# A change to a kernel

A Trainium2 kernel in Tile for eight cores. Each change is traced through the code before it is run; then its result is given, and at the end why.

## The inputs

From the reference program:

~~~python
D_MODEL = 1024
BATCH = 1
SEQ = 512
DEPTH = 1
CTX_LEN = 256
GRID_W = 64
CHUNK = 64
EPS = 1e-6
RET_HEADS = 4
RET_DK = 256
RET_DV = 512
RET_QK = RET_HEADS * RET_DK
RET_V = RET_HEADS * RET_DV
ROPE_THETA = 10000.0
ROPE_FREQS = RET_DK // 4
SSD_INNER = 2 * D_MODEL
SSD_HEADDIM = 64
SSD_HEADS = SSD_INNER // SSD_HEADDIM
SSD_GROUPS = 8
SSD_HPG = SSD_HEADS // SSD_GROUPS
SSD_STATE = 128
SSD_BC = SSD_GROUPS * SSD_STATE
SSD_CONV_W = 5
SSD_CONV_DIM = SSD_INNER + 2 * SSD_BC
SSD_NORM_GROUP = SSD_INNER // SSD_GROUPS
N_BRANCH = 2
IN_SIZES = (RET_QK, RET_QK, RET_V, RET_V, SSD_INNER, SSD_CONV_DIM, 2 * SSD_HEADS, N_BRANCH * D_MODEL)
IN_OFFSETS = tuple(int(o) for o in np.cumsum(IN_SIZES)[:-1])
IN_DIM = int(sum(IN_SIZES))
kernel_name = 'hybrid_retention_ssd_dit_layer'
_first_inputs = setup_float32
~~~

The reference program's inputs, by name, type and shape, before any split over the cores:

~~~text
x: bfloat16 [1, 512, 1024]
c: bfloat16 [1, 1024]
ctx: bfloat16 [1, 256, 1024]
c_ctx: bfloat16 [1024]
w_mod: bfloat16 [1, 1024, 3072]
b_mod: bfloat16 [1, 3072]
norm_pre_w: bfloat16 [1, 1024]
norm_post_w: bfloat16 [1, 1024]
w_in: bfloat16 [1, 1024, 14400]
ret_decay: bfloat16 [1, 2, 4]
ret_gn_w: bfloat16 [1, 2048]
ssd_conv_w: bfloat16 [1, 5, 4096]
ssd_conv_b: bfloat16 [1, 4096]
ssd_dt_bias: bfloat16 [1, 2, 32]
ssd_a_log: bfloat16 [1, 2, 32]
ssd_D: bfloat16 [1, 32]
ssd_norm_w: bfloat16 [1, 2048]
w_ret_o: bfloat16 [1, 2048, 1024]
w_ssd_o: bfloat16 [1, 2048, 1024]
w_out: bfloat16 [1, 1024, 1024]
~~~

## The kernel

This version passes the check below. Lines that stand in the diff are not repeated here, as marked.

~~~python
import numpy as np
import ml_dtypes
import concourse.bass as bass
import concourse.tile as tile
from concourse import mybir
from concourse.kernels.custom_comms.mesh import (
    tile_mesh_allgather_device,
    tile_mesh_alltoall_device,
)
A8 = ("core_a", "core_b", "hbm")
GROUPS = [list(range(8))]
BF = mybir.dt.bfloat16
F32 = mybir.dt.float32
AF = mybir.ActivationFunctionType
ALU = mybir.AluOpType
# ... lines 16 to 23 stand in the diff
        "ssd_a_log": (None, None, A8),
        "ssd_D": (None, A8),
        "ssd_norm_w": (None, A8),
    }
def rope_tables():
    t = np.arange(512)
    inv = 10000.0 ** (-np.arange(64, dtype=np.float64) / 64)
    ang = np.concatenate(
        [np.outer(inv, t // 64), np.outer(inv, t % 64)], axis=0
    )
    return np.concatenate([np.cos(ang), np.sin(ang)], axis=1).astype(ml_dtypes.bfloat16)
def kernel(tc, ins, outs):
    nc = tc.nc
    V, S, G, T, SP = nc.vector, nc.scalar, nc.gpsimd, nc.tensor, nc.sync
    out = outs[0]
    rope_dram = nc.inline_tensor(rope_tables(), name="rope_table")
    pid = nc.partition_id()
    head = pid // 2
    with tc.sbuf_pool(name="sb", bufs=1) as sb, tc.psum_pool(
        name="ps", bufs=1
    ) as pp:
        def sbt(shape, dt, name, bufs=1, tag=None):
            return sb.tile(shape, dt, name=name, tag=tag or name, bufs=bufs)
        def pst(name, dt=F32, cols=512):
            return pp.tile([128, cols], dt, name=name, tag="pj", bufs=5)
        def psx(name, dt=F32, cols=512):
            return pp.tile([128, cols], dt, name=name, tag="px", bufs=3)
        loads = {}
        def gate(load, *after):
# ... lines 53 to 81 stand in the diff
        mlt = sbt([128, 128], F32, "mlt")
# ... lines 83 to 88 stand in the diff
        ident = sbt([128, 128], BF, "ident")
# ... lines 90 to 95 stand in the diff
        sel(mle, ALU.is_ge, -1)
        mgtb = sbt([128, 128], BF, "mgtb")
        mltb = sbt([128, 128], BF, "mltb")
        mleb = sbt([128, 128], BF, "mleb")
        mgeb = sbt([128, 128], BF, "mgeb")
        for o, i in ((mgtb, mgt), (mltb, mlt), (mleb, mle), (mgeb, mge)):
            V.tensor_copy(o[:], i[:])
        half = sbt([128, 128], F32, "half")
        G.memset(half[:], 0.0)
# ... lines 105 to 201 stand in the diff
        V.tensor_copy(cwx[:, 384:512], cwb[:, bass.ds(pid * 128 + 3072, 128)])
        pr2 = psx("pr2", BF, 64)
        for ct in range(4):
            T.transpose(pr2[:, 6 * ct : 6 * ct + 6], cwx[:, 128 * ct : 128 * ct + 128], ident[0:6, 0:6])
        v2 = sbt([128, 4, 6], F32, "v2")
        V.tensor_copy(v2[:].rearrange("p a b -> p (a b)"), pr2[:, 0:24])
        dgw = sbt([128, 20, 128], BF, "dgw", tag="xw")
        for ct in range(4):
            G.tensor_tensor(dgw[:, 5 * ct : 5 * ct + 5, :], ident[:].unsqueeze(1).to_broadcast([128, 5, 128]), v2[:, ct, 0:5].unsqueeze(2).to_broadcast([128, 5, 128]), ALU.mult)
        bcf = sbt([128, 22], F32, "bcf")
        V.tensor_copy(bcf[:], bcb[:])
        dgD = sbt([128, 4, 128], BF, "dgD")
        for h in range(4):
            V.tensor_scalar(dgD[:, h, :], ident[:], bcf[:, 16 + h : 17 + h], None, ALU.mult)
        negA = sbt([128, 8], F32, "negA")
        S.activation(negA[:], bcf[:, 8:16], AF.Exp)
        V.tensor_copy(wv[:, :, 256:260], wdt[:, :, bass.ds(pid * 4, 4)])
        V.tensor_copy(wv[:, :, 260:264], wdt[:, :, bass.ds(pid * 4 + 32, 4)])
        act = []
        for ct in range(4):
            raw = sbt([128, 516], BF, f"raw{ct}", 2, tag="raw")
            G.memset(raw[:, 0:2], 0.0)
            G.memset(raw[:, 514:516], 0.0)
            p = pst("pxl")
            for k in range(8):
                T.matmul(p[:], wx[:, k, 128 * ct : 128 * ct + 128], hl[:, k, :], start=(k == 0), stop=(k == 7))
            S.copy(raw[:, 2:514], p[:])
            nt = 512
            if ct < 3:
                rawc = sbt([128, 260], BF, f"rawc{ct}", 2, tag="rawc")
                G.memset(rawc[:, 0:2], 0.0)
                G.memset(rawc[:, 258:260], 0.0)
                pc = pst("pxc", F32, 256)
                for k in range(8):
                    T.matmul(pc[:], wx[:, k, 128 * ct : 128 * ct + 128], hc[:, k, :], start=(k == 0), stop=(k == 7))
                S.copy(rawc[:, 2:258], pc[:])
                nt = 768
            a = sbt([128, nt], BF, f"act{ct}")
            act.append(a)
            q = psx("pcv")
            for k in range(5):
                T.matmul(q[:], dgw[:, 5 * ct + k, :], raw[:, k : k + 512], start=(k == 0), stop=(k == 4))
            S.activation(a[:, nt - 512 : nt], q[:], AF.Silu, bias=v2[:, ct, 5:6])
            if ct < 3:
                q = psx("pcvc", F32, 256)
                for k in range(5):
                    T.matmul(q[:], dgw[:, 5 * ct + k, :], rawc[:, k : k + 256], start=(k == 0), stop=(k == 4))
                S.activation(a[:, 0:256], q[:], AF.Silu, bias=v2[:, ct, 5:6])
        xs0, xs1, bT, cT = act
        vt = sbt([128, 6, 256], BF, "vt")
        dtr = sbt([128, 6, 8], F32, "dtr")
        for t in range(6):
            p = pst("pv", F32, 264)
            for k in range(8):
                lh = hc[:, k, 128 * t : 128 * t + 128] if t < 2 else hl[:, k, 128 * (t - 2) : 128 * (t - 2) + 128]
                T.matmul(p[:], lh, wv[:, k, :], start=(k == 0), stop=(k == 7))
            S.copy(vt[:, t, :], p[:, 0:256])
            V.tensor_tensor(dtr[:, t, :], p[:, 256:264], bcf[:, 0:8], ALU.add)
        dtf = dtr[:].rearrange("p a b -> p (a b)")
        sp1 = sbt([128, 48], F32, "sp1")
        S.activation(sp1[:], dtf, AF.Abs)
        S.activation(sp1[:], sp1[:], AF.Exp, scale=-1.0)
        S.activation(sp1[:], sp1[:], AF.Ln, bias=1.0)
        dt = sbt([128, 6, 8], F32, "dt")
        V.scalar_tensor_tensor(dt[:].rearrange("p a b -> p (a b)"), dtf, 0.0, sp1[:], ALU.max, ALU.add)
        av = sbt([128, 6, 8], F32, "av")
        V.scalar_tensor_tensor(av[:], dt[:], -1.0, negA[:].unsqueeze(1).to_broadcast([128, 6, 8]), ALU.mult, ALU.mult)
        pcs = psx("pcs", F32, 144)
        T.matmul(pcs[:, 0:24], mgt[:], av[:, :, 0:4], start=True, stop=True)
        T.matmul(pcs[:, 24:48], mlt[:], av[:, :, 4:8], start=True, stop=True)
        T.matmul(pcs[:, 48:72], mle[:], av[:, :, 0:4], start=True, stop=True)
        T.matmul(pcs[:, 72:96], mge[:], av[:, :, 4:8], start=True, stop=True)
        T.matmul(pcs[:, 96:144], onesf[:], av[:].rearrange("p a b -> p (a b)"), start=True, stop=True)
        ee = sbt([128, 144], F32, "ee")
        S.activation(ee[:], pcs[:], AF.Exp)
        wfb = sbt([128, 6, 2, 4], F32, "wfb")
        eev = ee[:, 0:48].rearrange("p (d c h) -> p c d h", d=2, c=6)
        V.tensor_tensor(wfb[:], eev, dt[:].rearrange("p c (d h) -> p c d h", d=2), ALU.mult)
        eiv = ee[:, 48:96].rearrange("p (d c h) -> p c d h", d=2, c=6)
        etot = ee[:, 96:144].rearrange("p (c d h) -> p c d h", c=6, d=2)
        cos, sin = rope[:, 0:512], rope[:, 512:1024]
        def perm(w, nm):
# ... lines 284 to 290 stand in the diff
        perms = {}
        def qk_lat(w, nm):
            wview = perm(w, nm)
            raws = []
            for b in range(2):
                p = pst("pqk")
                for k in range(8):
                    T.matmul(p[:], wview[b][:, k, :], hl[:, k, :], start=(k == 0), stop=(k == 7))
                r = sbt([128, 512], BF, f"{nm}raw{b}", tag=f"qkraw{b}")
                S.copy(r[:], p[:])
                raws.append(r)
            res = []
            for b in range(2):
                o = sbt([128, 512], BF, f"{nm}rot{b}")
                t1 = sbt([128, 512], BF, "ropet", 2)
                t2 = sbt([128, 512], BF, "ropet", 2)
                V.tensor_tensor(t1[:], raws[b][:], cos, ALU.mult)
                V.tensor_tensor(t2[:], raws[1 - b][:], sin, ALU.mult)
                V.tensor_tensor(o[:], t1[:], t2[:], ALU.subtract if b == 0 else ALU.add)
                res.append(o)
            return res
        kl = qk_lat(wk, "k")
        kcx = []
        for b in range(2):
            p = pst("pkc", F32, 256)
            for k in range(8):
                T.matmul(p[:], perms["k"][b][:, k, :], hc[:, k, :], start=(k == 0), stop=(k == 7))
            r = sbt([128, 256], BF, f"kcx{b}")
            S.copy(r[:], p[:])
            kcx.append(r)
        ql = qk_lat(wq, "q")
        ui = sbt([128, 896], F32, "ui")
        G.iota(ui[:], pattern=[[1, 896]], base=-384, channel_multiplier=-1, allow_small_or_imprecise_dtypes=True)
        lg = sbt([128, 2], F32, "lg")
        l1 = sbt([128, 2], F32, "l1")
        S.activation(l1[:], bcf[:, 20:22], AF.Abs)
        S.activation(l1[:], l1[:], AF.Exp, scale=-1.0)
        S.activation(l1[:], l1[:], AF.Ln, bias=1.0)
        V.scalar_tensor_tensor(lg[:], bcf[:, 20:22], 0.0, l1[:], ALU.min, ALU.subtract)
        nlb = sbt([128, 1], F32, "nlb")
        V.tensor_scalar(nlb[:], lg[:, 1:2], -1.0, None, ALU.mult)
        lnq = -float(np.log(16.0))
        bfc = sbt([128, 3], F32, "bfc")
        V.memset(bfc[:, 2:3], lnq)
        V.tensor_scalar(bfc[:, 0:1], lg[:, 0:1], 256.0, lnq, ALU.mult, ALU.add)
        V.tensor_scalar(bfc[:, 1:2], lg[:, 1:2], 512.0, lnq, ALU.mult, ALU.add)
        tu = sbt([128, 896], F32, "tu")
        tb = sbt([128, 896], F32, "tb")
        V.tensor_scalar(tu[:], ui[:], 0.0, lg[:, 0:1], ALU.max, ALU.mult)
        V.tensor_scalar(tb[:], ui[:], 0.0, nlb[:, 0:1], ALU.min, ALU.mult)
        V.tensor_tensor(tu[:], tu[:], tb[:], ALU.add)
        dl = sbt([128, 896], BF, "dl")
        S.activation(dl[:], tu[:], AF.Exp, bias=bfc[:, 2:3])
        df = sbt([128, 640], F32, "df", tag="tu")
        db = sbt([128, 640], F32, "db", tag="tb")
        S.activation(df[:], ui[:, 256:896], AF.Exp, bias=bfc[:, 0:1], scale=lg[:, 0:1])
        S.activation(db[:], ui[:, 256:896], AF.Exp, bias=bfc[:, 1:2], scale=nlb[:, 0:1])
        dc = sbt([128, 640], BF, "dc")
        V.tensor_tensor(dc[:], df[:], db[:], ALU.add)
        pr = sbt([128, 6, 512], BF, "pr")
        for j in range(6):
            p = psx("psc")
            for b in range(2):
                lh = kcx[b][:, 128 * j : 128 * j + 128] if j < 2 else kl[b][:, 128 * (j - 2) : 128 * (j - 2) + 128]
                T.matmul(p[:], lh, ql[b][:], start=(b == 0), stop=(b == 1))
            if j < 2:
                o = 128 - 128 * j
                dec = dc[:, o : o + 512]
            else:
                o = 384 - 128 * (j - 2)
                dec = dl[:, o : o + 512]
            V.tensor_tensor(pr[:, j, :], p[:], dec, ALU.mult)
        xst = sbt([128, 6, 256], BF, "xst")
        bt = sbt([128, 6, 128], BF, "bt")
        for c in range(6):
            p = psx("ptr", BF, 384)
            T.transpose(p[:, 0:128], xs0[:, 128 * c : 128 * c + 128], ident[:])
            T.transpose(p[:, 128:256], xs1[:, 128 * c : 128 * c + 128], ident[:])
            T.transpose(p[:, 256:384], bT[:, 128 * c : 128 * c + 128], ident[:])
            S.copy(xst[:, c, :], p[:, 0:256])
            V.tensor_copy(bt[:, c, :], p[:, 256:384])
        xw = sbt([128, 6, 2, 256], BF, "xw")
        for c in range(6):
            V.tensor_tensor(
                xw[:, c].rearrange("p d (h e) -> p d h e", h=4),
                xst[:, c, :].rearrange("p (h e) -> p h e", h=4).unsqueeze(1).to_broadcast([128, 2, 4, 64]),
                wfb[:, c].unsqueeze(3).to_broadcast([128, 2, 4, 64]),
                ALU.mult,
            )
        st = sbt([128, 4, 2, 256], BF, "st")
        def contr(c, d):
            p = psx("pct", F32, 256)
            T.matmul(p[:], bt[:, c, :], xw[:, c, d, :], start=True, stop=True)
            return p
        def bch(c, d):
            return etot[:, c, d].unsqueeze(2).to_broadcast([128, 4, 64])
        def hv(ap):
            return ap.rearrange("p (h e) -> p h e", h=4)
        s0 = sbt([128, 2, 256], BF, "s0")
        for d in range(2):
            first, second = (0, 1) if d == 0 else (1, 0)
            p = contr(first, d)
            V.tensor_copy(s0[:, d, :], p[:])
            order = [2, 3, 4, 5] if d == 0 else [5, 4, 3, 2]
            prev = s0[:, d, :]
            steps = [second] + order[:3]
            for c, tgt in zip(steps, order):
                p = contr(c, d)
                tm = sbt([128, 256], BF, "stm", 4)
                V.tensor_tensor(hv(tm[:]), hv(prev), bch(c, d), ALU.mult)
                V.tensor_tensor(st[:, tgt - 2, d, :], tm[:], p[:], ALU.add)
                prev = st[:, tgt - 2, d, :]
        pS = psx("pS")
        for c in range(4):
            T.matmul(pS[:, 128 * c : 128 * c + 128], bT[:, 256 + 128 * c : 384 + 128 * c], cT[:, 128 * c : 128 * c + 128], start=True, stop=True)
        ssc = sbt([128, 4, 128], BF, "ssc")
        S.copy(ssc[:].rearrange("p c i -> p (c i)"), pS[:])
        ddt = sbt([128, 6, 4], F32, "ddt")
        V.tensor_tensor(ddt[:], dt[:, :, 0:4], dt[:, :, 4:8], ALU.subtract)
        pin = [sbt([128, 2, 4, 128], BF, f"pin{i}", tag=f"kperm{i}") for i in range(2)]
        for c in range(4):
            cc = c + 2
            rf = sbt([128, 4, 128], BF, "rf", 2)
            rb = sbt([128, 4, 128], BF, "rb", 2)
            G.tensor_tensor(rf[:], mleb[:].unsqueeze(1).to_broadcast([128, 4, 128]), av[:, cc, 0:4].unsqueeze(2).to_broadcast([128, 4, 128]), ALU.mult)
            G.tensor_tensor(rb[:], mgeb[:].unsqueeze(1).to_broadcast([128, 4, 128]), av[:, cc, 4:8].unsqueeze(2).to_broadcast([128, 4, 128]), ALU.mult)
            p = psx("pseg")
            T.matmul(p[:], mgtb[:], rf[:].rearrange("p h i -> p (h i)"), start=True, stop=False)
            T.matmul(p[:], mltb[:], rb[:].rearrange("p h i -> p (h i)"), start=False, stop=True)
            le = sbt([128, 4, 128], BF, "le", 2)
            S.activation(le[:].rearrange("p h i -> p (h i)"), p[:], AF.Exp)
            mm = sbt([128, 4, 128], BF, "mm", 2)
            for h in range(4):
# ... lines 424 to 429 stand in the diff
            for k in range(8):
                T.matmul(p[:], hl[:, k, 128 * t : 128 * t + 128], wzg[:, k, :], start=(k == 0), stop=(k == 7))
            S.activation(zg[:, t, :], p[:], AF.Silu)
        gsrc = sbt([128, 8, 2, 64], BF, "gsrc")
        grcv = sbt([128, 8, 128], BF, "grcv")
        for b in range(2):
            p = pst("pgt")
# ... lines 437 to 443 stand in the diff
            load(wro[i // 2][:, 2 * (i % 2) : 2 * (i % 2) + 2, :], wrov[:, 2 * i : 2 * i + 2, :])
        for i in range(4):
            load(wo[i // 2][:, 2 * (i % 2) : 2 * (i % 2) + 2, :], wov[:, 2 * i : 2 * i + 2, :])
        xres = sbt([128, 512], BF, "xres")
        for hf in range(2):
            load(xres[64 * hf : 64 * hf + 64, :], ins["x"][0][bass.ds(pid * 64, 64), 512 * hf : 512 * hf + 512])
        yz = sbt([128, 4, 256], BF, "yz", tag="tu")
        sq2 = sbt([128, 4], F32, "sq2")
        rs2 = sbt([128, 4], F32, "rs2")
        sj = sbt([128, 256], BF, "sj", 2)
        for c in range(4):
            p = psx("pin_")
            T.matmul(p[:], cT[:, 128 * c : 128 * c + 128], st[:, c].rearrange("p d f -> p (d f)"), start=True, stop=True)
            yi = sbt([128, 2, 256], BF, "yi", 2)
            V.tensor_tensor(
                yi[:].rearrange("p d (h e) -> p d h e", h=4),
                p[:].rearrange("p (d h e) -> p d h e", d=2, h=4),
                eiv[:, c + 2].unsqueeze(3).to_broadcast([128, 2, 4, 64]),
                ALU.mult,
            )
            py = psx("py", F32, 256)
            T.matmul(py[:], ident[:], yi[:, 0, :], start=True, stop=False)
            T.matmul(py[:], ident[:], yi[:, 1, :], start=False, stop=False)
            for h in range(4):
                hs = slice(64 * h, 64 * h + 64)
                T.matmul(py[:, hs], pin[c // 2][:, c % 2, h, :], xst[:, c + 2, hs], start=False, stop=False)
                T.matmul(py[:, hs], dgD[:, h, :], xst[:, c + 2, hs], start=False, stop=(h == 3))
            V.tensor_tensor(yz[:, c, :], py[:], zg[:, c, 0:256], ALU.mult)
            S.activation(sj[:], yz[:, c, :], AF.Square, accum_out=sq2[:, c : c + 1])
        V.tensor_scalar(sq2[:], sq2[:], 1.0 / 256, EPS, ALU.mult, ALU.add)
        G.tensor_tensor(rs2[:], sq2[:], negh[:, 0:4], ALU.pow)
        ssrc = sbt([128, 8, 2, 64], BF, "ssrc")
        srcv = sbt([128, 8, 128], BF, "srcv")
        rsrc = sbt([128, 8, 2, 64], BF, "rsrc")
        rrcv = sbt([128, 8, 128], BF, "rrcv", tag="qperm1")
        def transpose_out(y, dst, wcol):
            for kt in range(2):
# ... lines 481 to 503 stand in the diff
        var = sbt([128, 4], F32, "var")
        V.tensor_tensor(var[:], mom[:, 0:4], mom[:, 0:4], ALU.mult)
        V.scalar_tensor_tensor(var[:], mom[:, 4:8], EPS, var[:], ALU.add, ALU.subtract)
        rs3 = sbt([128, 4], F32, "rs3")
        G.tensor_tensor(rs3[:], var[:], negh[:, 0:4], ALU.pow)
        for i in range(4):
# ... lines 510 to 516 stand in the diff
            for ct in range(8):
                for k in range(16):
                    T.matmul(p[:, 64 * ct : 64 * ct + 64], w[k // 4][:, k % 4, 128 * ct : 128 * ct + 128], rcv[:, k // 2, 64 * (k % 2) : 64 * (k % 2) + 64], start=(k == 0), stop=(k == 15))
            o = sbt([128, 8, 64], BF, nm + "g")
            V.scalar_tensor_tensor(o[:], gv[:, :, b, :], 1.0, p[:].rearrange("p (c t) -> p c t", t=64), ALU.add, ALU.mult)
            return o
        os_ = oproj([wso[:, 4 * i : 4 * i + 4, :] for i in range(4)], srcv, 1, "pos")
        or_ = oproj(wro, rrcv, 0, "por")
# ... lines 525 to 531 stand in the diff
            T.matmul(pgw[64 * hf : 64 * hf + 64, 128 * (b % 4) : 128 * (b % 4) + 128], gw[:, b : b + 1].to_broadcast([128, 64]), ident[:], start=True, stop=True)
        gwb = sbt([128, 512], F32, "gwb", tag="qperm0")
        S.copy(gwb[:], pgw[:])
        po = pst("po")
        for ct in range(8):
            for hf in range(2):
                T.matmul(po[64 * hf : 64 * hf + 64, :], mg[:, ct, :], wo[ct // 4][:, ct % 4, 512 * hf : 512 * hf + 512], start=(ct == 0), stop=(ct == 7))
        so = sbt([128, 1], F32, "so")
        oj = sbt([128, 512], BF, "oj")
        S.activation(oj[:], po[:], AF.Square, accum_out=so[:])
        pss = psx("pss", F32, 2)
        T.matmul(pss[:, 0:1], half[:], so[:], start=True, stop=True)
        so2 = sbt([128, 1], F32, "so2")
        V.tensor_scalar(so2[:], pss[:, 0:1], 1.0 / 1024, 4 * EPS, ALU.mult, ALU.add)
        rs4 = sbt([128, 1], F32, "rs4")
        G.tensor_tensor(rs4[:], so2[:], negh[:, 0:1], ALU.pow)
        of = sbt([128, 512], F32, "of", tag="wgt")
        V.scalar_tensor_tensor(of[:], po[:], rs4[:, 0:1], gwb[:], ALU.mult, ALU.mult)
# ... lines 550 to 556 stand in the diff
~~~

## The check

Each version is built for the chip and then run in the instruction-level simulator with its race detector on. The run must end, and the outputs must be finite and agree with the reference within bounds. A version can fail by a data race, a semaphore race, a deadlock, NaN or inf, wrong values, a read of memory that it has not written, or a refusal by the build. The simulator fills memory that was never written with NaN and refuses most reads of bytes that still belong to an earlier tile. Tile gives a tile its slot at its first write; tiles of one tag take their slots in the order in which the code first writes them, while other ready work may be reordered; a deadlock over slots is found when the kernel is built.

## Change 1, to the kernel above

~~~diff
--- before.py
+++ after.py
@@ -16,8 +16,6 @@
 EPS = 1e-6
 def input_shard_spec():
     return {
-        "w_mod": (None, None, A8),
-        "b_mod": (None, A8),
         "ret_decay": (None, None, ("core_a", "core_b")),
         "ret_gn_w": (None, A8),
         "ssd_dt_bias": (None, None, A8),
@@ -53,29 +51,30 @@
             for a in after:
                 tc.add_manual_dep(load.ins, a.ins.name, mybir.DependencyInfo(mybir.DependencyClass.Sync, mybir.DependencyReason.DATA), reason="load order")
             return load
-        rows1 = sbt([39, 128], BF, "rows1")
-        wmod = sbt([128, 8, 384], BF, "wmod", tag="w2")
+        rowsa = sbt([16, 128], BF, "rowsa")
+        rowsb = sbt([11, 128], BF, "rowsb")
+        rowsc = sbt([12, 128], BF, "rowsc")
+        wmod = sbt([128, 3, 8, 128], BF, "wmod", tag="w2")
         xl = sbt([128, 4, 1024], BF, "xl", tag="w0")
         xc = sbt([128, 2, 1024], BF, "xc", tag="zg")
+        cwb = sbt([6, 4096], BF, "cwb", tag="w3")
+        bcb = sbt([128, 22], BF, "bcb")
+        wx = sbt([128, 8, 512], BF, "wx", tag="w1")
+        wv = sbt([128, 8, 264], BF, "wv")
+        wdt = sbt([128, 8, 64], BF, "wdt")
         xlv = ins["x"][0].rearrange("(a p) d -> p a d", p=128)
-        SP.dma_start(out=rows1[0:8, :], in_=ins["c"].rearrange("o (a p) -> (o a) p", p=128))
-        S.dma_start(out=wmod[:], in_=ins["w_mod"][0].rearrange("(k p) n -> p k n", p=128))
-        SP.dma_start(out=rows1[8:16, :], in_=ins["c_ctx"].rearrange("(a p) -> a p", p=128))
-        S.dma_start(out=xl[:, 0:2, :], in_=xlv[:, 0:2, :])
-        SP.dma_start(out=rows1[16:19, :], in_=ins["b_mod"].rearrange("o (a p) -> (o a) p", p=128))
-        S.dma_start(out=xl[:, 2:4, :], in_=xlv[:, 2:4, :])
-        SP.dma_start(out=rows1[19:27, :], in_=ins["norm_pre_w"].rearrange("o (a p) -> (o a) p", p=128))
-        SP.dma_start(out=rows1[27:35, :], in_=ins["norm_post_w"].rearrange("o (a p) -> (o a) p", p=128))
-        SP.dma_start(out=rows1[35:37, :], in_=ins["ret_gn_w"].rearrange("o (a p) -> (o a) p", p=128))
-        SP.dma_start(out=rows1[37:39, :], in_=ins["ssd_norm_w"].rearrange("o (a p) -> (o a) p", p=128))
-        cwb = sbt([6, 4096], BF, "cwb", tag="w3")
-        SP.dma_start(out=cwb[0:5, :], in_=ins["ssd_conv_w"][0])
-        SP.dma_start(out=cwb[5:6, :], in_=ins["ssd_conv_b"][:, :])
-        bcb = sbt([128, 22], BF, "bcb")
-        SP.dma_start(out=bcb[:, 0:8], in_=ins["ssd_dt_bias"].rearrange("o a b -> (o a b)").partition_broadcast(128))
-        SP.dma_start(out=bcb[:, 8:16], in_=ins["ssd_a_log"].rearrange("o a b -> (o a b)").partition_broadcast(128))
-        SP.dma_start(out=bcb[:, 16:20], in_=ins["ssd_D"].rearrange("o a -> (o a)").partition_broadcast(128))
-        SP.dma_start(out=bcb[:, 20:22], in_=ins["ret_decay"].rearrange("o a b -> (o a b)").partition_broadcast(128))
+        xcv = ins["ctx"][0].rearrange("(a p) d -> p a d", p=128)
+        wmv = ins["w_mod"][0].rearrange("(k p) n -> p k n", p=128)
+        bmv = ins["b_mod"].rearrange("o (b r p) -> r (o b) p", b=3, p=128)
+        win = ins["w_in"][0].rearrange("(k p) n -> p k n", p=128)
+        SP.dma_start(out=rowsa[0:8, :], in_=ins["c"].rearrange("o (a p) -> (o a) p", p=128))
+        wm1 = S.dma_start(out=wmod[:, 0], in_=wmv[:, :, bass.ds(pid * 128, 128)])
+        SP.dma_start(out=rowsa[8:16, :], in_=ins["c_ctx"].rearrange("(a p) -> a p", p=128))
+        wm2 = SP.dma_start(out=wmod[:, 1], in_=wmv[:, :, bass.ds(pid * 128 + 1024, 128)])
+        S.dma_start(out=xl[:, 0, :], in_=xlv[:, 0, :])
+        SP.dma_start(out=xl[:, 1, :], in_=xlv[:, 1, :])
+        S.dma_start(out=xl[:, 2, :], in_=xlv[:, 2, :])
+        SP.dma_start(out=xl[:, 3, :], in_=xlv[:, 3, :])
         onesf = sbt([128, 128], F32, "onesf")
         V.memset(onesf[:], 1.0)
         mgt = sbt([128, 128], F32, "mgt")
@@ -83,6 +82,8 @@
         mle = sbt([128, 128], F32, "mle")
         mge = sbt([128, 128], F32, "mge")
         idf = sbt([128, 128], F32, "idf")
+        warm = sbt([128, 1], F32, "warm")
+        S.activation(warm[:], onesf[:, 0:1], AF.Tanh)
         def sel(o, op, sign):
             G.affine_select(out=o[:], in_=onesf[:], pattern=[[-sign, 128]], compare_op=op, fill=0.0, base=0, channel_multiplier=sign)
         sel(idf, ALU.is_equal, 1)
@@ -90,6 +91,106 @@
         V.tensor_copy(ident[:], idf[:])
         negh = sbt([128, 8], F32, "negh")
         V.memset(negh[:], -0.5)
+        G.dma_start(out=rowsb[0:3, :], in_=bmv[bass.ds(pid, 1)].rearrange("r b p -> (r b) p"))
+        G.dma_start(out=rowsb[3:11, :], in_=ins["norm_pre_w"].rearrange("o (a p) -> (o a) p", p=128))
+        G.dma_start(out=cwb[0:5, :], in_=ins["ssd_conv_w"][0])
+        G.dma_start(out=cwb[5:6, :], in_=ins["ssd_conv_b"][:, :])
+        pr1 = psx("pr1", BF, 64)
+        T.transpose(pr1[:, 0:16], rowsa[:], ident[0:16, 0:16])
+        scb = sbt([128, 2, 8], BF, "scb")
+        th = sbt([128, 16], F32, "th")
+        S.activation(th[:], pr1[:, 0:16], AF.Tanh, scale=0.5)
+        V.scalar_tensor_tensor(scb[:].rearrange("p a b -> p (a b)"), th[:], 1.0, pr1[:, 0:16], ALU.add, ALU.mult)
+        pr1b = psx("pr1b", BF, 64)
+        T.transpose(pr1b[:, 0:11], rowsb[:], ident[0:11, 0:11])
+        v1b = sbt([128, 11], F32, "v1b")
+        V.tensor_copy(v1b[:], pr1b[:, 0:11])
+        pm = psx("pm", F32, 8)
+        for b in range(2):
+            for k in range(8):
+                T.matmul(pm[:, 2 * b : 2 * b + 2], wmod[:, b, k, :], scb[:, :, k], start=(k == 0), stop=(k == 7))
+        mods = sbt([128, 2, 2], F32, "mods")
+        V.scalar_tensor_tensor(mods[:], pm[:, 0:4].rearrange("p (a b) -> p a b", b=2), 0.5, v1b[:, 0:2].unsqueeze(2).to_broadcast([128, 2, 2]), ALU.mult, ALU.add)
+        modv = sbt([128, 8, 4], F32, "modv")
+        tile_mesh_allgather_device(tc, modv[:], mods[:].rearrange("p a b -> p (a b)"), "R p f -> S p R f", replica_groups=GROUPS, stream="mod")
+        lastsend = [tc.last_collective.last_trigger]
+        queue = []
+        def load(o, i, depth=2):
+            d = SP.dma_start(out=o, in_=i)
+            if len(queue) < depth:
+                gate(d, lastsend[0])
+            else:
+                gate(d, queue[-depth])
+            queue.append(d)
+        for t in range(2):
+            gate(SP.dma_start(out=xc[:, t, :], in_=xcv[:, t, :]), wm1, wm2)
+        load(wx[:, :, 0:128], win[:, :, bass.ds(pid * 256 + 8192, 128)], 4)
+        load(wx[:, :, 128:256], win[:, :, bass.ds(pid * 256 + 8320, 128)], 4)
+        load(wx[:, :, 256:384], win[:, :, bass.ds(pid * 128 + 10240, 128)], 4)
+        load(wx[:, :, 384:512], win[:, :, bass.ds(pid * 128 + 11264, 128)], 4)
+        SP.dma_start(out=bcb[:, 0:8], in_=ins["ssd_dt_bias"].rearrange("o a b -> (o a b)").partition_broadcast(128))
+        SP.dma_start(out=bcb[:, 8:16], in_=ins["ssd_a_log"].rearrange("o a b -> (o a b)").partition_broadcast(128))
+        load(wdt[:], win[:, :, 12288:12352], 4)
+        load(wv[:, :, 0:256], win[:, :, bass.ds(pid * 256 + 2048, 256)], 4)
+        SP.dma_start(out=bcb[:, 16:20], in_=ins["ssd_D"].rearrange("o a -> (o a)").partition_broadcast(128))
+        SP.dma_start(out=bcb[:, 20:22], in_=ins["ret_decay"].rearrange("o a b -> (o a b)").partition_broadcast(128))
+        wkq = sbt([128, 2, 8, 256], BF, "wkq", tag="w3")
+        wk, wq = wkq[:, 0], wkq[:, 1]
+        load(wk, win[:, :, bass.ds(head * 256 + 1024, 256)], 4)
+        load(wq, win[:, :, bass.ds(head * 256, 256)], 4)
+        rope = sbt([128, 1024], BF, "rope", tag="rsrc")
+        load(rope[:], rope_dram[:, :], 4)
+        wzg = sbt([128, 8, 512], BF, "wzg")
+        load(wzg[:, :, 0:256], win[:, :, bass.ds(pid * 256 + 6144, 256)], 4)
+        load(wzg[:, :, 256:512], win[:, :, bass.ds(pid * 256 + 4096, 256)], 4)
+        SP.dma_start(out=rowsc[0:8, :], in_=ins["norm_post_w"].rearrange("o (a p) -> (o a) p", p=128))
+        SP.dma_start(out=rowsc[8:10, :], in_=ins["ret_gn_w"].rearrange("o (a p) -> (o a) p", p=128))
+        SP.dma_start(out=rowsc[10:12, :], in_=ins["ssd_norm_w"].rearrange("o (a p) -> (o a) p", p=128))
+        load(wmod[:, 2], wmv[:, :, bass.ds(pid * 128 + 2048, 128)], 4)
+        wgt = sbt([128, 8, 256], BF, "wgt")
+        load(wgt[:, :, 0:128], win[:, :, bass.ds(pid * 128 + 12352, 128)], 4)
+        load(wgt[:, :, 128:256], win[:, :, bass.ds(pid * 128 + 13376, 128)], 4)
+        wso = sbt([128, 16, 1024], BF, "wso")
+        wsov = ins["w_ssd_o"][0].rearrange("(k p) n -> p k n", p=128)
+        wrov = ins["w_ret_o"][0].rearrange("(k p) n -> p k n", p=128)
+        wov = ins["w_out"][0].rearrange("(k p) n -> p k n", p=128)
+        for i in range(8):
+            load(wso[:, 2 * i : 2 * i + 2, :], wsov[:, 2 * i : 2 * i + 2, :])
+        scl = sbt([128, 8, 2], F32, "scl")
+        ssq = sbt([128, 6], F32, "ssq")
+        sqj = sbt([128, 1024], BF, "sqj", tag="ssrc")
+        sqj2 = sbt([128, 1024], BF, "sqj2", tag="srcv")
+        rst = sbt([128, 6], F32, "rst")
+        diag = sbt([128, 6, 128], BF, "diag")
+        hl = sbt([128, 8, 512], BF, "hl")
+        hc = sbt([128, 8, 256], BF, "hc")
+        def rows_norm(a):
+            for t in (a, a + 1):
+                src = xl[:, t, :] if t < 4 else xc[:, t - 4, :]
+                if t % 2 == 0:
+                    S.activation(sqj[:], src, AF.Square, accum_out=ssq[:, t : t + 1])
+                else:
+                    V.scalar_tensor_tensor(sqj2[:], src, 1.0, src, ALU.mult, ALU.mult, accum_out=ssq[:, t : t + 1])
+            V.tensor_scalar(ssq[:, a : a + 2], ssq[:, a : a + 2], 1.0 / 1024, EPS, ALU.mult, ALU.add)
+            G.tensor_tensor(rst[:, a : a + 2], ssq[:, a : a + 2], negh[:, a : a + 2], ALU.pow)
+            for t in (a, a + 1):
+                V.tensor_scalar(diag[:, t, :], ident[:], rst[:, t : t + 1], None, ALU.mult)
+        rows_norm(0)
+        rows_norm(2)
+        V.scalar_tensor_tensor(scl[:], modv[:, :, 2:4], 1.0, v1b[:, 3:11].unsqueeze(2).to_broadcast([128, 8, 2]), ALU.add, ALU.mult)
+        def hmake(d, dst, src, n, o, c):
+            p = pst("phl", F32, 128 * n)
+            for t in range(n):
+                T.matmul(p[:, 128 * t : 128 * t + 128], src[:, t, 128 * d : 128 * d + 128], diag[:, o + t, :], start=True, stop=True)
+            if d % 2 == 0:
+                V.tensor_scalar(dst[:, d, :], p[:], scl[:, d, c : c + 1], modv[:, d, c : c + 1], ALU.mult, ALU.add)
+            else:
+                S.activation(dst[:, d, :], p[:], AF.Identity, bias=modv[:, d, c : c + 1], scale=scl[:, d, c : c + 1])
+        for d in range(8):
+            hmake(d, hl, xl, 4, 0, 0)
+        rows_norm(4)
+        for d in range(8):
+            hmake(d, hc, xc, 2, 4, 1)
         sel(mgt, ALU.is_gt, 1)
         sel(mge, ALU.is_ge, 1)
         sel(mlt, ALU.is_gt, -1)
@@ -105,97 +206,6 @@
         for a in range(2):
             for b in range(2):
                 G.tensor_copy(half[64 * a : 64 * a + 64, 64 * b : 64 * b + 64], idf[64 * a : 64 * a + 64, 64 * a : 64 * a + 64])
-        pr1 = psx("pr1", BF, 64)
-        T.transpose(pr1[:, 0:39], rows1[:], ident[0:39, 0:39])
-        v1 = sbt([128, 39], F32, "v1")
-        V.tensor_copy(v1[:], pr1[:, 0:39])
-        scb = sbt([128, 2, 8], BF, "scb")
-        th = sbt([128, 16], F32, "th")
-        S.activation(th[:], v1[:, 0:16], AF.Tanh, scale=0.5)
-        V.scalar_tensor_tensor(th[:], th[:], 1.0, v1[:, 0:16], ALU.add, ALU.mult)
-        V.tensor_scalar(scb[:].rearrange("p a b -> p (a b)"), th[:], 0.5, None, ALU.mult)
-        pm = psx("pm", F32, 8)
-        for b in range(3):
-            for k in range(8):
-                T.matmul(pm[:, 2 * b : 2 * b + 2], wmod[:, k, 128 * b : 128 * b + 128], scb[:, :, k], start=(k == 0), stop=(k == 7))
-        mods = sbt([128, 3, 2], F32, "mods")
-        V.tensor_tensor(mods[:], pm[:, 0:6].rearrange("p (a b) -> p a b", b=2), v1[:, 16:19].unsqueeze(2).to_broadcast([128, 3, 2]), ALU.add)
-        moda = sbt([128, 8, 6], F32, "moda")
-        tile_mesh_allgather_device(tc, moda[:], mods[:].rearrange("p a b -> p (a b)"), "R p f -> S p R f", replica_groups=GROUPS)
-        lastsend = [tc.last_collective.last_trigger]
-        queue = []
-        def load(o, i, depth=2):
-            d = SP.dma_start(out=o, in_=i)
-            if len(queue) < depth:
-                gate(d, lastsend[0])
-            else:
-                gate(d, queue[-depth])
-            queue.append(d)
-        win = ins["w_in"][0].rearrange("(k p) n -> p k n", p=128)
-        wx = sbt([128, 8, 512], BF, "wx", tag="w1")
-        wv = sbt([128, 8, 264], BF, "wv")
-        wdt = sbt([128, 8, 64], BF, "wdt")
-        load(xc[:], ins["ctx"][0].rearrange("(a p) d -> p a d", p=128), 4)
-        load(wx[:, :, 0:256], win[:, :, bass.ds(pid * 256 + 8192, 256)], 4)
-        load(wx[:, :, 256:384], win[:, :, bass.ds(pid * 128 + 10240, 128)], 4)
-        load(wx[:, :, 384:512], win[:, :, bass.ds(pid * 128 + 11264, 128)], 4)
-        load(wdt[:], win[:, :, 12288:12352], 4)
-        load(wv[:, :, 0:256], win[:, :, bass.ds(pid * 256 + 2048, 256)], 4)
-        wkq = sbt([128, 2, 8, 256], BF, "wkq", tag="w3")
-        wk, wq = wkq[:, 0], wkq[:, 1]
-        load(wk, win[:, :, bass.ds(head * 256 + 1024, 256)], 4)
-        load(wq, win[:, :, bass.ds(head * 256, 256)], 4)
-        rope = sbt([128, 1024], BF, "rope", tag="rsrc")
-        load(rope[:], rope_dram[:, :], 4)
-        wzg = sbt([128, 8, 512], BF, "wzg")
-        load(wzg[:, :, 0:256], win[:, :, bass.ds(pid * 256 + 6144, 256)], 4)
-        load(wzg[:, :, 256:512], win[:, :, bass.ds(pid * 256 + 4096, 256)], 4)
-        wgt = sbt([128, 8, 256], BF, "wgt")
-        load(wgt[:, :, 0:128], win[:, :, bass.ds(pid * 128 + 12352, 128)], 4)
-        load(wgt[:, :, 128:256], win[:, :, bass.ds(pid * 128 + 13376, 128)], 4)
-        wso = sbt([128, 16, 1024], BF, "wso")
-        wsov = ins["w_ssd_o"][0].rearrange("(k p) n -> p k n", p=128)
-        wrov = ins["w_ret_o"][0].rearrange("(k p) n -> p k n", p=128)
-        wov = ins["w_out"][0].rearrange("(k p) n -> p k n", p=128)
-        for i in range(8):
-            load(wso[:, 2 * i : 2 * i + 2, :], wsov[:, 2 * i : 2 * i + 2, :])
-        modv = moda[:].rearrange("p r (b c) -> p (r b) c", c=2)
-        scl = sbt([128, 8, 2], F32, "scl")
-        V.scalar_tensor_tensor(scl[:], modv[:, 8:16, :], 1.0, v1[:, 19:27].unsqueeze(2).to_broadcast([128, 8, 2]), ALU.add, ALU.mult)
-        ssq = sbt([128, 6], F32, "ssq")
-        sqj = sbt([128, 1024], BF, "sqj", tag="ssrc")
-        sqj2 = sbt([128, 1024], BF, "sqj2", tag="srcv")
-        rst = sbt([128, 6], F32, "rst")
-        for t in range(6):
-            src = xl[:, t, :] if t < 4 else xc[:, t - 4, :]
-            if t % 2 == 0:
-                S.activation(sqj[:], src, AF.Square, accum_out=ssq[:, t : t + 1])
-            else:
-                V.scalar_tensor_tensor(sqj2[:], src, 1.0, src, ALU.mult, ALU.mult, accum_out=ssq[:, t : t + 1])
-        for a, b in ((0, 4), (4, 6)):
-            V.tensor_scalar(ssq[:, a:b], ssq[:, a:b], 1.0 / 1024, EPS, ALU.mult, ALU.add)
-            G.tensor_tensor(rst[:, a:b], ssq[:, a:b], negh[:, a:b], ALU.pow)
-        diag = sbt([128, 6, 128], BF, "diag")
-        for t in range(6):
-            V.tensor_scalar(diag[:, t, :], ident[:], rst[:, t : t + 1], None, ALU.mult)
-        hl = sbt([128, 8, 512], BF, "hl")
-        hc = sbt([128, 8, 256], BF, "hc")
-        for d in range(8):
-            p = pst("phl")
-            for t in range(4):
-                T.matmul(p[:, 128 * t : 128 * t + 128], xl[:, t, 128 * d : 128 * d + 128], diag[:, t, :], start=True, stop=True)
-            if d % 2 == 0:
-                V.tensor_scalar(hl[:, d, :], p[:], scl[:, d, 0:1], modv[:, d, 0:1], ALU.mult, ALU.add)
-            else:
-                S.activation(hl[:, d, :], p[:], AF.Identity, bias=modv[:, d, 0:1], scale=scl[:, d, 0:1])
-        for d in range(8):
-            p = pst("phc", F32, 256)
-            for t in range(2):
-                T.matmul(p[:, 128 * t : 128 * t + 128], xc[:, t, 128 * d : 128 * d + 128], diag[:, 4 + t, :], start=True, stop=True)
-            if d % 2 == 0:
-                V.tensor_scalar(hc[:, d, :], p[:], scl[:, d, 1:2], modv[:, d, 1:2], ALU.mult, ALU.add)
-            else:
-                S.activation(hc[:, d, :], p[:], AF.Identity, bias=modv[:, d, 1:2], scale=scl[:, d, 1:2])
         cwx = sbt([6, 512], BF, "cwx")
         V.tensor_copy(cwx[:, 0:256], cwb[:, bass.ds(pid * 256, 256)])
         V.tensor_copy(cwx[:, 256:384], cwb[:, bass.ds(pid * 128 + 2048, 128)])
@@ -284,7 +294,7 @@
             res = []
             for b in range(2):
                 o = sbt([128, 8, 128], BF, f"{nm}perm{b}", tag=f"{nm}perm{b}")
-                G.tensor_copy(o[:].rearrange("p k (a f) -> p k a f", a=2), w.rearrange("p k (a b f) -> p k b a f", a=2, b=2)[:, :, b])
+                V.tensor_copy(o[:].rearrange("p k (a f) -> p k a f", a=2), w.rearrange("p k (a b f) -> p k b a f", a=2, b=2)[:, :, b])
                 res.append(o)
             perms[nm] = res
             return res
@@ -424,6 +434,15 @@
                 V.tensor_scalar(mm[:, h, :], mleb[:], ddt[:, cc, h : h + 1], dt[:, cc, 4 + h : 5 + h], ALU.mult, ALU.add)
             V.tensor_tensor(mm[:], mm[:], ssc[:, c, :].unsqueeze(1).to_broadcast([128, 4, 128]), ALU.mult)
             V.tensor_tensor(pin[c // 2][:, c % 2], mm[:], le[:], ALU.mult)
+        pr1c = psx("pr1c", BF, 64)
+        T.transpose(pr1c[:, 0:12], rowsc[:], ident[0:12, 0:12])
+        v1c = sbt([128, 12], F32, "v1c")
+        V.tensor_copy(v1c[:], pr1c[:, 0:12])
+        pmg = psx("pmg", F32, 8)
+        for k in range(8):
+            T.matmul(pmg[:, 0:1], wmod[:, 2, k, :], scb[:, 0, k : k + 1], start=(k == 0), stop=(k == 7))
+        stt = sbt([128, 9], F32, "stt")
+        V.scalar_tensor_tensor(stt[:, 8:9], pmg[:, 0:1], 0.5, v1b[:, 2:3], ALU.mult, ALU.add)
         zg = sbt([128, 4, 512], BF, "zg")
         for t in range(4):
             p = pst("pzg")
@@ -437,7 +456,7 @@
             for k in range(8):
                 T.matmul(p[:], wgt[:, k, 128 * b : 128 * b + 128], hl[:, k, :], start=(k == 0), stop=(k == 7))
             S.activation(gsrc[:, :, b, :], p[:].rearrange("p (s t) -> p s t", t=64), AF.Tanh, scale=0.5)
-        tile_mesh_alltoall_device(tc, grcv[:], gsrc[:].rearrange("p s b t -> p s (b t)"), replica_groups=GROUPS)
+        tile_mesh_alltoall_device(tc, grcv[:], gsrc[:].rearrange("p s b t -> p s (b t)"), replica_groups=GROUPS, stream="gate")
         wro = [sbt([128, 4, 1024], BF, f"wro{i}", tag=f"w{i}") for i in range(4)]
         wo = [sbt([128, 4, 1024], BF, f"wo{i}", tag=("wzg", "hl")[i]) for i in range(2)]
         for i in range(8):
@@ -481,23 +500,22 @@
                 p = psx("pto", BF, 512)
                 for c in range(4):
                     T.transpose(p[:, 128 * c : 128 * c + 128], y[:, c, 128 * kt : 128 * kt + 128], ident[:])
-                V.tensor_scalar(dst[:, :, kt, :], p[:].rearrange("p (s t) -> p s t", t=64), v1[:, 35 + wcol + kt : 36 + wcol + kt], None, ALU.mult)
+                V.tensor_scalar(dst[:, :, kt, :], p[:].rearrange("p (s t) -> p s t", t=64), v1c[:, 8 + wcol + kt : 9 + wcol + kt], None, ALU.mult)
         for c in range(4):
             V.tensor_scalar(yz[:, c, :], yz[:, c, :], rs2[:, c : c + 1], None, ALU.mult)
         transpose_out(yz, ssrc, 2)
-        tile_mesh_alltoall_device(tc, srcv[:], ssrc[:].rearrange("p s b t -> p s (b t)"), replica_groups=GROUPS)
+        tile_mesh_alltoall_device(tc, srcv[:], ssrc[:].rearrange("p s b t -> p s (b t)"), replica_groups=GROUPS, stream="ssd")
         yr = sbt([128, 4, 256], BF, "yr", tag="tb")
-        stt = sbt([128, 8], F32, "stt")
         for i in range(4):
             p = psx("ppv", F32, 256)
             for j in range(6):
                 T.matmul(p[:], pr[:, j, 128 * i : 128 * i + 128], vt[:, j, :], start=(j == 0), stop=(j == 5))
             S.activation(yr[:, i, :], p[:], AF.Identity, accum_out=stt[:, i : i + 1])
             S.activation(sj[:], p[:], AF.Square, accum_out=stt[:, 4 + i : 5 + i])
-        sta = sbt([128, 8, 8], F32, "sta")
-        tile_mesh_allgather_device(tc, sta[:], stt[:], "R p f -> S p R f", replica_groups=GROUPS)
+        sta = sbt([128, 8, 9], F32, "sta")
+        tile_mesh_allgather_device(tc, sta[:], stt[:], "R p f -> S p R f", replica_groups=GROUPS, stream="stat")
         pst2 = sbt([128, 2, 8], F32, "pst2")
-        V.tensor_copy(pst2[:], sta[:, bass.ds(head * 2, 2), :])
+        V.tensor_copy(pst2[:], sta[:, bass.ds(head * 2, 2), 0:8])
         mom = sbt([128, 8], F32, "mom")
         V.tensor_tensor(mom[:], pst2[:, 0, :], pst2[:, 1, :], ALU.add)
         V.tensor_scalar(mom[:], mom[:], 1.0 / 512, None, ALU.mult)
@@ -510,7 +528,7 @@
             V.tensor_scalar(yr[:, i, :], yr[:, i, :], mom[:, i : i + 1], rs3[:, i : i + 1], ALU.subtract, ALU.mult)
             V.tensor_tensor(yr[:, i, :], yr[:, i, :], zg[:, i, 256:512], ALU.mult)
         transpose_out(yr, rsrc, 0)
-        tile_mesh_alltoall_device(tc, rrcv[:], rsrc[:].rearrange("p s b t -> p s (b t)"), replica_groups=GROUPS)
+        tile_mesh_alltoall_device(tc, rrcv[:], rsrc[:].rearrange("p s b t -> p s (b t)"), replica_groups=GROUPS, stream="ret")
         gv = grcv[:].rearrange("p r (b t) -> p r b t", b=2)
         def oproj(w, rcv, b, nm):
             p = pst(nm)
@@ -525,7 +543,7 @@
         mg = sbt([128, 8, 64], BF, "mg")
         V.tensor_tensor(mg[:], os_[:], or_[:], ALU.add)
         gw = sbt([128, 8], BF, "gw")
-        V.tensor_tensor(gw[:], modv[:, 16:24, 0], v1[:, 27:35], ALU.mult)
+        V.tensor_tensor(gw[:], sta[:, :, 8], v1c[:, 0:8], ALU.mult)
         pgw = psx("pgw")
         for b in range(8):
             hf = b // 4
@@ -550,7 +568,7 @@
         ob = sbt([128, 512], BF, "ob")
         V.tensor_tensor(ob[:], of[:], xres[:], ALU.add)
         oa = sbt([128, 8, 512], BF, "oa", tag="w0")
-        tile_mesh_allgather_device(tc, oa[:], ob[:], "R p f -> S p R f", replica_groups=GROUPS)
+        tile_mesh_allgather_device(tc, oa[:], ob[:], "R p f -> S p R f", replica_groups=GROUPS, stream="out")
         ov = out[0].rearrange("(r t) (h c) -> h t r c", t=64, h=2)
         SP.dma_start(out=ov[0], in_=oa[0:64])
         S.dma_start(out=ov[1], in_=oa[64:128])
~~~

### Trace

1. Hunks in order.
   - Shard spec: `w_mod` and `b_mod` become whole on each core.
   - Head: `rows1` becomes `rowsa`, `rowsb`, `rowsc`; `wmod` is `[128, 3, 8, 128]` (tag `w2`); loads are reissued on SP and S.
   - `warm` gets a Tanh.
   - Large block: `pr1`, `pr1b`, `pm` (tag `px`), `mods`, `modv`, all weight loads, `rows_norm` and `hmake` move up; G issues four DMAs.
   - The old block is removed.
   - `perm` copies move from G to V.
   - `pr1c`, `pmg` and `stt[:, 8:9]` are added before `zg`.
   - `stream=` is added to each collective; `stt`/`sta` are widened to 9; `v1` becomes `v1c`; `gw` reads `sta[:, :, 8]`.

2. Modulation columns. The old core held 384 contiguous columns, so block 3r+b of 24 came from core r, and the consumers used blocks 0:8 as shift, 8:16 as scale, 16:24 as gate. The new reads are `pid * 128`, `pid * 128 + 1024` and `pid * 128 + 2048` of the whole 3072 columns. Core 0 takes blocks 0, 8, 16; core 3 takes 3, 11, 19; core 7 takes 7, 15, 23, ending at column 3072, in bounds. `mods` is (b, c), flattened to shift-latent, shift-ctx, scale-latent, scale-ctx. After the gather, `modv[:, r, 0:2]` is shift block r and `2:4` is scale block r. `hmake` reads `modv[:, d, c : c + 1]` and `scl` reads `modv[:, :, 2:4]`, which match.

3. Bias rows. `"o (b r p) -> r (o b) p"` with b=3 gives r=8, strides r 128, b 1024. `bmv[bass.ds(pid, 1)]` keeps r at size 1, and `"r b p -> (r b) p"` merges it with b. Are strides 128 and 1024 mergeable? With r of size 1 its stride addresses nothing, and the result is three rows at 128·pid + 1024·b. Whether the builder's rearrange drops a size-1 dim before checking strides is not visible; the address itself is right. A residual build risk remains here.

4. Is the silu factor kept? Old: 0.5·(tanh(x/2)+1)·x. New `scb` holds (tanh+1)·x, and the 0.5 is applied in `V.scalar_tensor_tensor(mods[:], pm[:, 0:4]..., 0.5, v1b[:, 0:2]..., ALU.mult, ALU.add)`. For the gate, `stt[:, 8:9]` likewise has 0.5 and `v1b[:, 2:3]`. Doubling is exact in bf16, so precision is unchanged. The `scb` instruction has one PSUM input (`pr1`) and one SBUF input (`th`), within the limit of one PSUM tensor input that the Trainium skill's PSUM page gives. `pr1` is bf16 and only read, and such reads may have any dtype.

5. Transposes. `rowsa` has rows 0:16, written by 0:8 and 8:16. `rowsb` has 3+8=11, all written on G. `rowsc` has 8+2+2=12. Each identity slice matches: 16, 11, 12. The 11-column output is odd in count; the skill says the half-word after the last element is zeroed, and that lands at column 11 of a 64-wide tile, which nobody reads. `v1b[:, 3:11]` is norm_pre, `v1c[:, 0:8]` norm_post, and `v1c[:, 8 + wcol + kt]` is 8, 9 for ret (wcol 0) and 10, 11 for ssd (wcol 2). These match.

6. `pm` accumulation. b=0 writes columns 0:2 over k=0..7 and stops; b=1 then starts at 2:4. The second start clears bits of the bank, but group 0 is already complete and its data stays. `pm[:, 0:4]` is all written before its read. `pmg[:, 0:1]` is a single group over k=0..7.

7. Gate path. `wmod[:, 2]` is loaded through `load` before `wso`, and read by `pmg`. Could `wro[2]`, tag `w2`, take the slot sooner? The `wro` loads stand later in the code than `pmg`, so their first write waits for `wmod`'s release. That load shares the tile with the reads of parts 0 and 1, and they touch other bytes. `scb` has its own tag and stays. `stt[:, 8:9]` comes from V; the other eight columns come from `accum_out` on S; the gather reads all nine after those. `sta[:, bass.ds(head * 2, 2), 0:8]` keeps the old shape, and `gw` reads `sta[:, :, 8]`, `[128, 8]`, against `v1c[:, 0:8]`: block r of gate times block r of norm_post, as before with `modv[:, 16:24, 0]`.

8. Slot cycle on `w3`. `cwb` is first written by G, `wkq` by SP, in that code order. The `wk` load waits until the `cwx` copies on V finish. What stands before those copies? V runs `rows_norm(0)`, `(2)`, `scl`, `hmake`, `rows_norm(4)`. These need `xl`, `modv` and `xc`. The two `xc` DMAs are issued on SP ahead of `wk`, gated only on `wm1`, `wm2`, which are already issued. `bcb` columns 16:22 are also issued ahead of `wk`. Nothing that V needs before `cwx` sits behind `wk` on SP, so the cycle does not close.

9. Gates in `load`. The queue starts empty; the four `wx` pieces wait for `lastsend[0]`, the trigger of the mod gather. That needs `mods`, hence `wmod` 0 and 1, `rowsa`, `rowsb`, none of which is gated. The fifth, `wdt`, waits on the first `wx` piece; `wk` waits on the third. In the middle, `wzg`'s second half waits on `wk`. All point backwards. The pieces of `wx` cover 0:128 to 384:512, with `8192` and `8320` equal to the old 256-wide read.

10. Row norms. `rows_norm(0)`, `(2)`, `(4)` cover t=0..5. For a=4, `negh[:, 4:6]` is inside 8 columns and was set by `V.memset(negh[:], -0.5)` earlier; `ident` is also earlier. `src = xc[:, t - 4, :]` gives 0 and 1. `hmake(d, hc, xc, 2, 4, 1)` uses `diag[:, 4 + t]`, n=2, 256 columns; for hl n=4, 512 columns, one bank. `diag` for 4, 5 is written before it.

11. PSUM slots. `px` has three: `pr1`, `pr1b`, `pm`, then `pr2`. The fourth waits for one of these, and `th` and `scb`, the readers of `pr1`, do not wait for it. `pr1c` and `pmg` follow `pseg`, and each evacuates by one V instruction. No ring forms.

12. Reused tags with moved first writes: `xc` (`zg`) is read by the hc matmuls before `zg` is written; `sqj` (`ssrc`) and `sqj2` (`srcv`) are last used in `rows_norm(4)`, long before their successors; `rope` (`rsrc`) is unchanged. `rowsc` is small. Net SBUF growth is roughly half a KiB.

13. `perm` on V: both operands are `[128, 8, 2, 64]` bf16 in SBUF, a legal copy, with every element named once. `warm` reads `onesf`, which is set before; its result is unread, which harms nothing.

14. Streams. Is one semaphore now shared by different counts? Six names, `mod`, `gate`, `ssd`, `stat`, `ret`, `out`, are each used once in printed lines, so no two visible calls share a stream. The helper's body is unprinted, and the Trainium skill does not say how it allocates semaphores. The receive tiles `srcv`, `rrcv` and `oa` reuse slots; the protection of peers' writes lies in the helper too, and rests on nothing printed.

15. Weighing. Values, indices, slots and order agree on every traced line. The riskiest new access is `sta[:, :, 8]`, closed by the write `stt[:, 8:9]` before the `stat` gather. The remaining doubts are the `(r b)` merge, the size of the stream resources, and the ordering between separately named streams. The forecast is that the version will pass.

Verdict before the run: it passes the check (chance of passing: 73 in 100).

### Result

The version passed the check.

## Why change 1 passed

A near version deadlocked:

~~~text
concourse.bass_interp.DeadlockException: Deadlock detected!
Tile kraw0_613 (needed by I-614, InstTensorCopy from kernel.py::311) is waiting for a slot of tag 'qkraw0' of pool 'sb' (bufs=1); all of that tag's slots are held by wmg_111.
Tile rf_886 (needed by I-888, InstTensorTensor from kernel.py::426) is waiting for a slot of tag 'rf' (without tag= or offset=, a tile's tag is its name) of pool 'sb' (bufs=2); all of that tag's slots are held by rf_854, rf_870.
Tile rb_887 (needed by I-889, InstTensorTensor from kernel.py::427) is waiting for a slot of tag 'rb' (without tag= or offset=, a tile's tag is its name) of pool 'sb' (bufs=2); all of that tag's slots are held by rb_855, rb_871.
[cut]
~~~

From that version to this one:

~~~diff
--- before.py
+++ after.py
@@ -55,6 +55,5 @@
         rowsb = sbt([11, 128], BF, "rowsb")
         rowsc = sbt([12, 128], BF, "rowsc")
-        wmod = sbt([128, 2, 8, 128], BF, "wmod", tag="w2")
-        wmg = sbt([128, 8, 128], BF, "wmg", tag="qkraw0")
+        wmod = sbt([128, 3, 8, 128], BF, "wmod", tag="w2")
         xl = sbt([128, 4, 1024], BF, "xl", tag="w0")
         xc = sbt([128, 2, 1024], BF, "xc", tag="zg")
@@ -148,5 +147,5 @@
         SP.dma_start(out=rowsc[8:10, :], in_=ins["ret_gn_w"].rearrange("o (a p) -> (o a) p", p=128))
         SP.dma_start(out=rowsc[10:12, :], in_=ins["ssd_norm_w"].rearrange("o (a p) -> (o a) p", p=128))
-        load(wmg[:], wmv[:, :, bass.ds(pid * 128 + 2048, 128)], 4)
+        load(wmod[:, 2], wmv[:, :, bass.ds(pid * 128 + 2048, 128)], 4)
         wgt = sbt([128, 8, 256], BF, "wgt")
         load(wgt[:, :, 0:128], win[:, :, bass.ds(pid * 128 + 12352, 128)], 4)
@@ -442,5 +441,5 @@
         pmg = psx("pmg", F32, 8)
         for k in range(8):
-            T.matmul(pmg[:, 0:1], wmg[:, k, :], scb[:, 0, k : k + 1], start=(k == 0), stop=(k == 7))
+            T.matmul(pmg[:, 0:1], wmod[:, 2, k, :], scb[:, 0, k : k + 1], start=(k == 0), stop=(k == 7))
         stt = sbt([128, 9], F32, "stt")
         V.scalar_tensor_tensor(stt[:, 8:9], pmg[:, 0:1], 0.5, v1b[:, 2:3], ALU.mult, ALU.add)
~~~

The place most easily broken is the lifetime of the gate weights: they are loaded early and read late, by `pmg`. The line that keeps this right is `load(wmod[:, 2], ...)`, which puts them in the `wmod` tile, tag `w2`. The next printed tile of that tag is `wro[2]`, and its loads stand after the `pmg` matmuls, so nothing that `pmg` needs waits for `w2`.

The near version kept them in `wmg`, `tag="qkraw0"`, one slot. The message says kraw0_613 waits for that slot, held by wmg_111. The waiting copy is likely `S.copy(r[:], p[:])` in `qk_lat`. `wmg` is freed only after the `pmg` matmuls. `pmg` takes a `px` slot, and tiles of one tag are first written in code order, so `psc` comes first. `psc` multiplies `kl` and `ql`, which are built from the `qkraw0` tiles. Thus `kraw0` waits for `wmg`, `wmg` for `pmg`, `pmg` for `psc`, and `psc` for `kraw0`. The `rf` and `rb` waits are likely downstream: `pseg`, their reader, stands behind `psc` in `px` too.

The deciding rule, slots per tag taken in order of first write, is stated with the check; the message confirms the held slot. Tile found the cycle while building, so no program reached a chip.

The trace in hindsight. The forecast was right. Step 7 decided it: "The `wro` loads stand later in the code than `pmg`" is the lifetime argument on which the near version turns, and the code bears it out. Step 15 ranks `sta[:, :, 8]` as riskiest; the near run points instead to the slot of `wmod[:, 2]`, which step 7 had closed. Step 1's "all weight loads" overstates the move: the `wro` and `wo` loads stay where they were, after the gate exchange. Recounted: gates `wdt` on the first `wx` piece, `wk` on the third, `wzg`'s second half on `wk`; core 7's blocks 7, 15, 23; `rowsb` 3+8 rows. Step 3's `(r b)` merge and step 14's stream helper rested on unprinted builder or helper behaviour; the pass settles them for build and simulator only.

To carry over. When a tile loaded early and read late is given a shared tag, find that tag's next tile and check that nothing the late read needs, PSUM slots taken in code order included, depends on that next tile.
